# A change to a kernel

A Trainium2 kernel in Tile for eight cores. Each change is traced through the code before it is run; then its result is given, and at the end why.

## The inputs

From the reference program:

~~~python
D_MODEL = 1024
BATCH = 1
SEQ = 1024
DEPTH = 1
HEAD_DIM = 64
N_Q_HEADS = 8
N_KV_HEADS = 2
Q_PER_KV = N_Q_HEADS // N_KV_HEADS
ATTN_WIDTH = N_Q_HEADS * HEAD_DIM
KV_WIDTH = N_KV_HEADS * HEAD_DIM
WINDOW = 128
BLOCK = 128
N_BUCKETS = 32
MAX_DISTANCE = 128
SSM_HEAD_DIM = 64
SSM_HEADS = 8
SSM_GROUPS = 2
HEADS_PER_GROUP = SSM_HEADS // SSM_GROUPS
SSM_WIDTH = SSM_HEADS * SSM_HEAD_DIM
D_STATE = 128
CONV_K = 4
CHUNK = 128
XBC_WIDTH = SSM_WIDTH + 2 * SSM_GROUPS * D_STATE
MIX_WIDTH = ATTN_WIDTH + SSM_WIDTH
IN_WIDTH = ATTN_WIDTH + 2 * KV_WIDTH + SSM_WIDTH + XBC_WIDTH + SSM_HEADS
D_FF = -(-8 * D_MODEL // (3 * 256)) * 256
EPS = 1e-6
kernel_name = "hymba_swa_sink_ssd_adaln_block"
_first_inputs = setup_float32
_narrow_inputs = setup_float32
~~~

The reference program's inputs, by name, type and shape, before any split over the cores:

~~~text
x: bfloat16 [1, 1024, 1024]
c: bfloat16 [1, 1024]
ada_w: bfloat16 [1, 1024, 6144]
ada_b: bfloat16 [1, 6144]
norm1: bfloat16 [1, 1024]
w_in: bfloat16 [1, 1024, 2312]
conv_w: bfloat16 [1, 4, 1024]
conv_b: bfloat16 [1, 1024]
dt_bias: bfloat16 [1, 8]
A_log: bfloat16 [1, 8]
D_skip: bfloat16 [1, 8]
sinks: bfloat16 [1, 8]
attn_out_norm: bfloat16 [1, 512]
ssm_out_norm: bfloat16 [1, 512]
w_o: bfloat16 [1, 1024, 1024]
norm2: bfloat16 [1, 1024]
w_gate_up: bfloat16 [1, 1024, 5632]
w_down: bfloat16 [1, 2816, 1024]
rel_bias: bfloat16 [32, 8]
final_norm: bfloat16 [1024]
~~~

## The kernel

This version passes the check below. Parts that the changes do not touch are left out, as marked.

~~~python
from contextlib import ExitStack
import ml_dtypes
import numpy as np
from concourse import bass, mybir
from concourse.libnrt import (
    TRN2_NUM_CORES_PER_NODE as NODE,
    PhysicalAddress,
    get_dma_mask_from_physical,
    logical_to_physical_core_id,
)
I32 = mybir.dt.int32
BF, F16, F32 = mybir.dt.bfloat16, mybir.dt.float16, mybir.dt.float32
F = mybir.ActivationFunctionType
A = mybir.AluOpType
AX = mybir.AxisListType.X
# ... lines 16 to 35 left out
def _consts():
    bf = ml_dtypes.bfloat16
    mats = np.zeros((128, 4 * 128 + 384), np.float32)
# ... lines 39 to 49 left out
    flags = np.zeros((8, 128, 16), np.float32)
# ... lines 51 to 59 left out
        flags[r] = row
# ... lines 61 to 63 left out
def _arms(tc, engines):
    for arm in tc.SwitchCoreId(engines, n=4 * NODE):
# ... lines 66 to 69 left out
        def route(rank, base=base, n4=n4, me=me):
            to = _phys(base + rank, n4)
            pa = PhysicalAddress.from_phys(to)
            return dict(pid=pa.pnc, routing_id=pa.rid, dma_engine_mask=get_dma_mask_from_physical(me, to))
# ... lines 74 to 76 left out
def kernel(tc, ins, outs):
    nc = tc.nc
    V, S, G, T = nc.vector, nc.scalar, nc.gpsimd, nc.tensor
    mats_np, flags_np = _consts()
    mats_d = nc.inline_tensor(mats_np, name="mats_const")
    flags_d = nc.inline_tensor(flags_np, name="flags_const")
    out = outs[0]
    ins = {k: v[:] for k, v in ins.items()}
    EXPLN, TANH, SILU = "natural_log_exp_and_others", "exp_and_others", "silu_and_others"
    ET = mybir.EngineType
    es = ExitStack()
    with es:
        cp = es.enter_context(tc.sbuf_pool(name="cp", bufs=1))
        wk = es.enter_context(tc.sbuf_pool(name="wk", bufs=2))
        pp = es.enter_context(tc.psum_pool(name="pp", bufs=8))
        dp = es.enter_context(tc.tile_pool(name="dp", bufs=1, space=bass.MemoryType.DRAM))
        def ps(shape, dt=F32, name="ps"):
            return pp.tile(shape, dt, name=name, tag="b")
        def ct(shape, dt, name, tag=None):
            return cp.tile(shape, dt, name=name, tag=tag or name)
        def after(a, *bs):
            for b in bs:
                tc.add_manual_dep(
                    a.ins,
                    b.ins.name,
# ... lines 102 to 105 left out
        ag2 = ct([128, 8, 32], F32, "ag2")
        agA = ct([128, 2, 8], F32, "agA")
        agD = ct([128, 8, 4], F32, "agD")
        agT = ct([128, 8, 256], BF, "agT")
        rx = ct([128, 2, 1024], BF, "rx")
        rx2 = ct([128, 2, 1024], BF, "rx2")
        gath = ct([128, 2, 4, 1024], BF, "gath")
        cc = es.enter_context(
# ... lines 114 to 120 stand in the diff
        sems = list(cc.sems)
        sem = sems.pop
        S.preload_act_table_set(EXPLN)
        ada = ct([128, 6144], BF, "ada")
        queue = [nc.sync.dma_start(out=ada[:, 0:2048], in_=ins["ada_w"][0, :, 0:2048])]
        def ld(dst, src, depth=2, gate=None):
            d = nc.sync.dma_start(out=dst, in_=src)
            if len(queue) >= depth:
                after(d, queue[-depth])
            if gate is not None:
                after(d, gate)
            queue.append(d)
        pid = nc.sync.partition_id()
        par = pid % 2
        p0 = pid // 2
        gpar = nc.gpsimd.partition_id() % 2
        vpar = nc.vector.partition_id() % 2
# ... lines 138 to 144 stand in the diff
        nc.scalar.dma_start(out=prA[48:56, :], in_=row(ins["norm1"], 8))
        nc.scalar.dma_start(out=prA[56:64, :], in_=row(ins["norm2"], 8))
        relb = ct([33, 4], BF, "relb")
# ... lines 148 to 159 stand in the diff
        cwx = ins["conv_w"][0, :, bass.ds(gpar * 256, 256)].rearrange("k (u f) -> k u f", u=2)
        G.dma_start(out=prB[0:8, :], in_=cwx)
        cwb = ins["conv_w"][0].rearrange("k (s f) -> k s f", f=256)[:, 2:4, bass.ds(gpar * 128, 128)]
        G.dma_start(out=prB[8:16, :], in_=cwb)
        G.dma_start(out=prB[16:18, :], in_=row(ins["attn_out_norm"], 2))
        G.dma_start(out=prB[18:20, :], in_=row(ins["ssm_out_norm"], 2))
        ident = mats[:, 0:128]
        triu = mats[:, 128:256]
        anti = mats[:, 256:384]
        slow = mats[:, 384:512]
        onehot = mats[0:33, 512:896]
        ones1 = ct([1, 256], BF, "ones1")
        V.memset(ones1[:], 1.0)
        onesf = ct([128, 128], F32, "onesf")
        V.memset(onesf[:], 1.0)
        kz = ct([128, 2, 384], F16, "kz")
# ... lines 176 to 178 left out
        def rstd(dst, ms):
            n = ms.shape[-1]
            l = wk.tile([128, 4], F32, name="lnr")
            S.activation(l[:, 0:n], ms, F.Ln, bias=eps[:])
            S.activation(dst, l[:, 0:n], F.Exp, scale=-0.5)
# ... lines 184 to 194 left out
        cond = ct([128, 1], F16, "cond")
# ... lines 196 to 198 left out
        V.tensor_tensor(cond[:], ce[:], c_in[:], A.mult)
        id16 = ct([128, 128], F16, "id16")
        triuf = ct([128, 128], F32, "triuf")
        V.tensor_copy(id16[:], ident)
        pm = ps([128, 16], name="pm")
        for j in range(16):
            T.matmul(pm[:, j : j + 1], ada[:, j * 128 : j * 128 + 128], cond[:], start=True, stop=True)
        m1 = ct([128, 16], F32, "m1")
        m1_ready = V.tensor_copy(m1[:], pm[:])
        V.tensor_copy(triuf[:], triu)
        s_ = sem()
        n1 = cc.remote_dma_broadcast_einops(ag1[:], m1[:], remote_sem=s_, repeat="R p f -> S p R f")
        cc.wait_inc(s_, n1, acquire=[ag1[:]])
        win = ins["w_in"][0].rearrange("(k p) c -> p k c", p=128)
        wx = ct([128, 8, 512], BF, "wx")
# ... lines 214 to 230 stand in the diff
        ld(wo[:, 2:4, :], wov[bass.ds(par * 256 + 512, 256), :].rearrange("(t p) d -> p t d", p=128))
        wgu_in = ins["w_gate_up"][0].rearrange("(k p) c -> p k c", p=128)
        wg = ct([128, 8, 1408], BF, "wg")
        wu = ct([128, 8, 1408], BF, "wu")
        chunks = [(o, 256) for o in range(0, 1280, 256)] + [(1280, 128)]
        for o, n in chunks:
            ld(wg[:, :, o : o + n], wgu_in[:, :, bass.ds(par * 1408 + o, n)])
            ld(wu[:, :, o : o + n], wgu_in[:, :, bass.ds(par * 1408 + 2816 + o, n)])
        wd = ct([128, 11, 1024], BF, "wd")
        wdv = ins["w_down"][0].rearrange("(t p) d -> p t d", p=128)
        for o, n in ((0, 2), (2, 2), (4, 2), (6, 2), (8, 2), (10, 1)):
            ld(wd[:, o : o + n, :], wdv[:, o : o + n, :])
        fnb = ct([128, 1024], BF, "fnb")
        fn_ap = ins["final_norm"]
        ld(fnb[:], bass.AP(tensor=fn_ap.tensor, offset=fn_ap.offset, ap=[[0, 128], [1, 1024]]))
# ... lines 246 to 251 left out
        pc = ct([128, 64], F32, "pc")
# ... lines 253 to 255 left out
        pcb = ct([128, 20], F32, "pcb")
# ... lines 257 to 259 left out
        G.dma_start(out=fdr[:], in_=fb[:])
        hrow = ct([1, 16], BF, "hrow")
        for n, nm in enumerate(("dt_bias", "A_log", "D_skip", "sinks")):
            G.dma_start(out=hrow[:, 4 * n : 4 * n + 4], in_=ins[nm])
        cbr = ct([1, 512], BF, "cbr")
        G.dma_start(out=cbr[:, 0:256], in_=ins["conv_b"][:, bass.ds(gpar * 256, 256)])
        cbv = ins["conv_b"].rearrange("o (s f) -> o s f", f=256)
        G.dma_start(
            out=cbr[:, 256:512].rearrange("o (s f) -> o s f", s=2), in_=cbv[:, 2:4, bass.ds(gpar * 128, 128)]
        )
        bias = ct([128, 4, 256], BF, "bias")
        fd = fdr[:]
        win_ap = bass.AP(tensor=fd.tensor, offset=fd.offset, ap=[[1, 128], [384, 4], [1, 256]])
        G.dma_start(out=bias[:], in_=win_ap)
        sq = ct([128, 1024], BF, "sq")
        ss = ct([128, 3], F32, "ss")
# ... lines 276 to 286 stand in the diff
            V.tensor_scalar(dgx[:, t, :], ident, rs[:, t : t + 1], None, A.mult)
        mod = ct([128, 48], F32, "mod")
        a1 = ct([128, 8], F32, "a1")
        hT = ct([128, 8, 384], F16, "hT")
        pxt = []
        for k in range(8):
            p_ = ps([128, 384], name="pxt")
            for t in (1, 2, 0):
                o = t * 128
                T.matmul(p_[:, o : o + 128], xt[:, t, k * 128 : k * 128 + 128], dgx[:, t, :], start=True, stop=True)
            pxt.append(p_)
        V.tensor_reduce(mod[:, 0:16], ag1[:].rearrange("p r j -> p j r"), AX, A.add)
        V.tensor_tensor(mod[:, 0:16], mod[:, 0:16], pc[:, 0:16], A.add)
        V.scalar_tensor_tensor(a1[:], mod[:, 8:16], 1.0, pc[:, 48:56], A.add, A.mult)
        for k in range(8):
            if k % 2 == 0:
# ... lines 303 to 314 stand in the diff
                V.tensor_copy(xbT[:, u, 0:259], px[u][:])
            G.tensor_scalar(xbT[:, u, 0:3], xbT[:, u, 0:3], flags[:, 1:2], None, A.mult)
        pdt = ps([128, 8], name="pdt")
        for j in range(2):
            for k in range(8):
                T.matmul(
                    pdt[:, 4 * j : 4 * j + 4],
                    hT[:, k, 128 + j * 128 : 256 + j * 128],
                    wz[:, k, 256:260],
# ... lines 324 to 326 left out
        phb = ps([128, 16], name="phb")
        T.matmul(phb[:], ones1[:, 0:128], hrow[:], start=True, stop=True)
# ... lines 329 to 332 left out
        S.activation(ea[:], alg, F.Exp)
        def b2(ap):
            return ap.unsqueeze(1).to_broadcast([128, 2, 4])
# ... lines 336 to 338 left out
        V.tensor_tensor(jr(dtr[:]), jr(pdt[:]), b2(dtb), A.add)
        ax = ct([128, 8], F32, "ax")
        V.scalar_tensor_tensor(ax[:], dtr[:], -1.0, dtr[:], A.mult, A.max)
        S.activation(ax[:], ax[:], F.Exp, scale=-1.0)
        S.activation(ax[:], ax[:], F.Ln, bias=1.0)
        S.preload_act_table_set(TANH)
        V.tensor_scalar(cbr[:], cbr[:], 0.5, None, A.mult)
        dt_ = ct([128, 8], F32, "dt_")
# ... lines 347 to 356 stand in the diff
        acs = ct([128, 16], F32, "acs")
        V.tensor_copy(acs[:], pa[:])
# ... lines 359 to 375 stand in the diff
        nD = cc.remote_dma_broadcast_einops(agD[:], Dp[:], remote_sem=s_, repeat="R p f -> S p R f")
        cc.wait_inc(s_, nD, acquire=[agD[:]])
        dtd = ct([128, 12], F32, "dtd")
# ... lines 379 to 404 stand in the diff
        ssA = ct([128, 2], F32, "ssA")
        at = [{}, {}]
        def scores(j):
            a = at[j]
            a["mx"] = wk.tile([128, 4], F32, name="mx")
            a["esk"] = wk.tile([128, 4], F32, name="esk")
            a["rsum"] = wk.tile([128, 4], F32, name="rsum")
            a["s"] = []
            for u in range(2):
                p_ = ps([128, 2, 256], name="pscore")
                a["s"].append(p_)
                for e in range(2):
                    h = 2 * u + e
                    T.matmul(
                        p_[:, e, :],
                        qT[:, u, j * 128 : j * 128 + 128],
                        kz[:, e, j * 128 : j * 128 + 256],
                        start=True,
                        stop=False,
                    )
                    if j == 0:
                        T.matmul(p_[:, e, 0:128], anti, bias0[:, h, :], start=False, stop=False)
                        T.matmul(p_[:, e, 128:256], anti, bias[:, h, 128:256], start=False, stop=True)
                    else:
                        T.matmul(p_[:, e, :], anti, bias[:, h, :], start=False, stop=True)
        def rowmax(j):
            a = at[j]
            for u in range(2):
                V.tensor_reduce(a["mx"][:, 2 * u : 2 * u + 2], a["s"][u][:], AX, A.max)
            V.tensor_tensor(a["mx"][:], a["mx"][:], snk, A.max)
            V.tensor_tensor(a["esk"][:], snk, a["mx"][:], A.subtract)
            V.tensor_scalar(a["mx"][:], a["mx"][:], -1.0, None, A.mult)
        def probs(j):
            a = at[j]
            a["P"] = wk.tile([128, 4, 256], F16, name="Pm", tag="a")
            for h in range(4):
                S.activation(
                    a["P"][:, h, :],
                    a["s"][h // 2][:, h % 2, :],
                    F.Exp,
                    bias=a["mx"][:, h : h + 1],
                    accum_out=a["rsum"][:, h : h + 1],
                )
            S.activation(a["esk"][:], a["esk"][:], F.Exp)
        def ptrans(j):
            a = at[j]
            ppt = ps([128, 8, 128], F16, "ppt")
            for h in range(4):
                for s_ in range(2):
                    T.transpose(ppt[:, 2 * h + s_, :], a["P"][:, h, s_ * 128 : s_ * 128 + 128], id16[:])
            a["PT"] = wk.tile([128, 8, 128], F16, name="PT", tag="b")
            V.tensor_copy(a["PT"][:, 0:4, :], ppt[:, 0:4, :])
            S.activation(a["PT"][:, 4:8, :], ppt[:, 4:8, :], F.Copy)
            V.tensor_tensor(a["rsum"][:], a["rsum"][:], a["esk"][:], A.add)
            V.reciprocal(a["rsum"][:], a["rsum"][:])
        def pvalue(j):
            a = at[j]
            po = ps([128, 4, 64], name="po")
            for h in range(4):
                for s_ in range(2):
                    T.matmul(po[:, h, :], a["PT"][:, 2 * h + s_, :], vt[:, j + s_, :], start=s_ == 0, stop=s_ == 1)
            V.tensor_tensor(hv(ya[:, j, :]), po[:], b64(a["rsum"][:]), A.mult)
            sj = wk.tile([128, 256], BF, name="sj")
            S.activation(sj[:], ya[:, j, :], F.Square, scale=512 ** -0.5, accum_out=ssA[:, j : j + 1])
# ... lines 469 to 479 stand in the diff
        S.activation(Br, ptB[:], F.Copy)
        ptx = ps([128, 2, 256], BF, "ptx")
        for u in range(2):
            for j in range(2):
                T.transpose(ptx[:, j, u * 128 : u * 128 + 128], xcT[:, u, j * 128 : j * 128 + 128], ident)
# ... lines 485 to 490 stand in the diff
        Tm = ct([128, 256], BF, "Tm")
        V.tensor_copy(Tm[:], pT[:])
# ... lines 493 to 516 stand in the diff
        yd = ct([128, 2, 256], F32, "yd")
        dI = ct([128, 4, 128], BF, "dI")
        def ssd_mats(j):
# ... lines 520 to 526 stand in the diff
            T.matmul(pcb_[:], xcT[:, 2, cs], xcT[:, 3, cs], start=True, stop=True)
            cbm = wk.tile([128, 128], BF, name="cbm")
            V.tensor_tensor(cbm[:], pcb_[:], triu, A.mult)
            V.tensor_tensor(W[:, j], L[:], cbm[:].unsqueeze(1).to_broadcast([128, 4, 128]), A.mult)
        def ssd_y(j):
            py = ps([128, 256], name="py")
            for r in range(4):
                o = slice(r * 64, r * 64 + 64)
# ... lines 535 to 549 stand in the diff
        fl4 = lambda c_: flags[:, c_ : c_ + 3].unsqueeze(2).to_broadcast([128, 3, 4])
        V.tensor_tensor(De[:], agDq[:, 0:3, bass.ds(vpar, 1), :].rearrange("p q g f -> p q (g f)"), fl4(2), A.mult)
        V.tensor_tensor(De[:], De[:], fl4(5), A.add)
        V.tensor_copy(wts[:, 0], fl4(2))
        V.tensor_tensor(wts[:, 0, 1, :], wts[:, 0, 1, :], De[:, 2, :], A.mult)
        V.tensor_tensor(De[:, 1, :], De[:, 1, :], De[:, 2, :], A.mult)
        V.tensor_tensor(wts[:, 0, 0, :], wts[:, 0, 0, :], De[:, 1, :], A.mult)
        V.tensor_tensor(wts[:, 1], wts[:, 0], cd[:, 0, :].unsqueeze(1).to_broadcast([128, 3, 4]), A.mult)
        yT = ct([128, 2, 4, 128], BF, "yT")
        agTq = agT[:].rearrange("p (q g) f -> p q g f", g=2)
        def carry(j):
# ... lines 561 to 580 stand in the diff
                T.matmul(pyo[:], xcT[:, 3, cs], S0[:], start=True, stop=False)
            for q in range(3):
                T.matmul(pyo[:], xcT[:, 3, cs], mst[:, j, q, :], start=(q == 0 and j == 0), stop=q == 2)
            yg = wk.tile([128, 256], F32, name="yg", tag="c")
# ... lines 585 to 643 stand in the diff
                o = slice(hf * 512, hf * 512 + 512)
                p_ = ps([128, 512], name="pw")
# ... lines 646 to 659 stand in the diff
        def resid(j, d, a, b):
            for hf in range(2):
                o = slice(hf * 512, hf * 512 + 512)
                d[j, hf] = ps([128, 512], name="pw")
                T.matmul(d[j, hf][:], ident, a[:, o], start=True, stop=False)
# ... lines 665 to 675 stand in the diff
            dg = wk.tile([128, 128], F16, name="dg")
# ... lines 677 to 695 stand in the diff
            n = min(2, 11 - i0)
            pgu = ps([128, 2, 2, 128], name="pgu")
            for i in range(n):
                for w_, wt in ((0, wg), (1, wu)):
                    for k in range(8):
                        T.matmul(
                            pgu[:, w_, i, :],
                            wt[:, k, (i0 + i) * 128 : (i0 + i) * 128 + 128],
                            h2T[:, k, rows],
                            start=k == 0,
                            stop=k == 7,
                        )
            sg = wk.tile([128, 2, 128], F32, name="sg", tag="c")
# ... lines 709 to 728 stand in the diff
            V.scalar_tensor_tensor(yo[:, j, 0, :], pd[j, 0][:], r1[:], fnb[:, 0:512], A.mult, A.mult)
            V.tensor_tensor(yo[:, j, 1, :], yb[:], fnb[:, 512:1024], A.mult)
        ov = out[0].rearrange("(p t q) d -> t q p d", p=4, t=2, q=128)
        def gather(j, groups):
            ss_ = [sem() for _ in groups]
            for r, route, incoming in _arms(tc, [ET.Pool, ET.SP]):
                p_, g_ = r // 2, r % 2
                mine = next(i for i, q in enumerate(groups) if p_ in q)
                dst = gath[:, j, p_, g_ * 512 : g_ * 512 + 512]
                cc.remote_dma(dst, yo[:, j, g_, :], remote_sem=ss_[mine], **route(0))
                if r == 0:
                    for s_, q in zip(ss_, groups):
                        lo, hi = q[0], q[-1] + 1
# ... lines 742 to 763 stand in the diff
        ffn_up(0, 4)
        ffn_up(0, 6)
        ffn_in2(1)
        for i0 in (8, 10):
            ffn_up(0, i0)
# ... lines 769 to 783 stand in the diff
~~~

## The check

Each version is built for the chip and then run in the instruction-level simulator with its race detector on. The run must end, and the outputs must be finite and agree with the reference within bounds. A version can fail by a data race, a semaphore race, a deadlock, NaN or inf, wrong values, a read of memory that it has not written, or a refusal by the build. The simulator fills memory that was never written with NaN and refuses most reads of bytes that still belong to an earlier tile. Tile gives a tile its slot at its first write; tiles of one tag take their slots in the order in which the code first writes them, while other ready work may be reordered; a deadlock over slots is found when the kernel is built.

## Change 1, to the kernel above

~~~diff
--- before.py
+++ after.py
@@ -114,7 +114,7 @@
             tc.collective(
                 replica_groups=[list(range(8))],
                 shared_outs=[ag1[:], ag2[:], agA[:], agD[:], agT[:], rx[:], rx2[:], gath[:]],
-                sems=18,
+                sems=24,
             )
         )
         es.enter_context(tc.manual_schedule(engines={ET.PE, ET.Activation, ET.DVE, ET.Pool}))
@@ -138,7 +138,6 @@
         c_in = ct([128, 1], BF, "c_in")
         nc.scalar.dma_start(out=c_in[:], in_=ins["c"].rearrange("o (p f) -> p (o f)", f=1))
         mats = ct([128, 896], BF, "mats")
-        nc.scalar.dma_start(out=mats[:], in_=mats_d[:, :])
         row = lambda ap, n: ap.rearrange("o (r f) -> (o r) f", r=n)
         prA = ct([64, 128], BF, "prA")
         nc.scalar.dma_start(out=prA[0:48, :], in_=row(ins["ada_b"], 48))
@@ -148,12 +147,10 @@
         V.memset(relb[:], 1.0)
         nc.scalar.dma_start(out=relb[0:32, :], in_=ins["rel_bias"])
         xt = ct([128, 3, 1024], BF, "xt")
-        ld(
-            xt[:, 1:3, :],
-            ins["x"][0, bass.ds(p0 * 256, 256), :].rearrange("(t p) d -> p t d", p=128),
-            4,
-        )
-        ld(xt[:, 0, :], ins["x"][0, bass.ds((p0 * 256 + 896) % 1024, 128), :], 4)
+        ld(xt[:, 1, :], ins["x"][0, bass.ds(p0 * 256, 128), :], 8)
+        ld(xt[:, 2, :], ins["x"][0, bass.ds(p0 * 256 + 128, 128), :], 8)
+        ld(mats[:], mats_d[:, :], 8)
+        ld(xt[:, 0, :], ins["x"][0, bass.ds((p0 * 256 + 896) % 1024, 128), :], 8)
         flags = ct([128, 16], F32, "flags")
         nc.sync.dma_start(out=flags[:], in_=flags_d[bass.ds(pid, 1), :, :].rearrange("o p f -> (o p) f"))
         prB = ct([20, 128], BF, "prB")
@@ -214,17 +211,17 @@
         wq = ct([128, 8, 384], BF, "wq")
         wv = ct([128, 8, 64], BF, "wv")
         wz = ct([128, 8, 260], BF, "wz")
-        ld(wx[:, :, 0:256], win[:, :, bass.ds(par * 256 + 1280, 256)], 4)
-        ld(wx[:, :, 256:384], win[:, :, bass.ds(par * 128 + 1792, 128)], 4, gate=m1_ready)
+        ld(wx[:, :, 0:256], win[:, :, bass.ds(par * 256 + 1280, 256)], 4, gate=m1_ready)
+        ld(wx[:, :, 256:384], win[:, :, bass.ds(par * 128 + 1792, 128)], 4)
         ld(wx[:, :, 384:512], win[:, :, bass.ds(par * 128 + 2048, 128)], 3)
         ld(wz[:, :, 256:260], win[:, :, bass.ds(par * 4 + 2304, 4)], 4)
         ld(wq[:, :, 256:320], win[:, :, bass.ds(par * 64 + 512, 64)], 4)
         ld(wq[:, :, 320:384], win[:, :, bass.ds(par * 64 + 512, 64)], 4)
         ld(wq[:, :, 0:256], win[:, :, bass.ds(par * 256, 256)], 4)
+        ld(ada[:, 2048:4096], ins["ada_w"][0, :, 2048:4096], 3)
+        ld(ada[:, 4096:6144], ins["ada_w"][0, :, 4096:6144], 3)
         ld(wv[:], win[:, :, bass.ds(par * 64 + 640, 64)], 4)
         ld(wz[:, :, 0:256], win[:, :, bass.ds(par * 256 + 768, 256)], 3)
-        ld(ada[:, 2048:4096], ins["ada_w"][0, :, 2048:4096], 3)
-        ld(ada[:, 4096:6144], ins["ada_w"][0, :, 4096:6144], 3)
         wo = ct([128, 4, 1024], BF, "wo")
         wov = ins["w_o"][0]
         ld(wo[:, 0:2, :], wov[bass.ds(par * 256, 256), :].rearrange("(t p) d -> p t d", p=128))
@@ -276,11 +273,6 @@
         rs = ct([128, 3], F32, "rs")
         for t in (1, 2, 0):
             S.activation(sq[:], xt[:, t, :], F.Square, scale=1.0 / 32, accum_out=ss[:, t : t + 1])
-        diag = ct([128, 16, 128], BF, "diag")
-        for k in range(4):
-            for u in range(4):
-                c_ = 2 * k + u if u < 2 else 6 + 2 * k + u
-                V.tensor_scalar(diag[:, 4 * k + u, :], ident, pcb[:, c_ : c_ + 1], 0.5, A.mult, A.mult)
         dgx = ct([128, 3, 128], F16, "dgx")
         rstd(rs[:], ss[:])
         for t in (1, 2, 0):
@@ -303,12 +295,16 @@
                 V.tensor_scalar(hT[:, k, :], pxt[k][:], a1[:, k : k + 1], mod[:, k : k + 1], A.mult, A.add)
             else:
                 S.activation(hT[:, k, :], pxt[k][:], F.Identity, bias=mod[:, k : k + 1], scale=a1[:, k : k + 1])
+        diag = ct([128, 16, 128], BF, "diag")
+        for k in range(4):
+            for u in range(4):
+                c_ = 2 * k + u if u < 2 else 6 + 2 * k + u
+                V.tensor_scalar(diag[:, 4 * k + u, :], ident, pcb[:, c_ : c_ + 1], 0.5, A.mult, A.mult)
         xbT = ct([128, 4, 264], F16, "xbT")
         px = [ps([128, 259], name="px") for _ in range(4)]
-        for k in range(8):
-            for u in range(4):
-                T.matmul(px[u][:], wx[:, k, u * 128 : u * 128 + 128], hT[:, k, 125:384], start=k == 0, stop=k == 7)
-        for u in (2, 0, 1, 3):
+        for k, u in [(k, u) for us in ((0, 1), (2,), (3,)) for k in range(8) for u in us]:
+            T.matmul(px[u][:], wx[:, k, u * 128 : u * 128 + 128], hT[:, k, 125:384], start=k == 0, stop=k == 7)
+        for u in range(4):
             if u % 2:
                 S.activation(xbT[:, u, 0:259], px[u][:], F.Copy)
             else:
@@ -347,10 +343,29 @@
         V.scalar_tensor_tensor(dt_[:], dtr[:], 0.0, ax[:], A.max, A.add)
         dtA = ct([128, 8], F32, "dtA")
         V.scalar_tensor_tensor(jr(dtA[:]), jr(dt_[:]), -1.0, b2(ea[:]), A.mult, A.mult)
+        def b64(ap, n=4):
+            return ap.unsqueeze(2).to_broadcast([128, n, 64])
+        def hv(ap):
+            return ap.rearrange("p (r d) -> p r d", d=64)
+        xcT = ct([128, 4, 256], BF, "xcT")
+        def conv(u):
+            pcv = ps([128, 256], name="pcv")
+            T.matmul(pcv[:], cbr[:, u * 128 : u * 128 + 128], ones1[:], start=True, stop=False)
+            for k in (3, 2, 1, 0):
+                T.matmul(pcv[:], diag[:, 4 * k + u, :], xbT[:, u, k : k + 256], start=False, stop=k == 0)
+            th = wk.tile([128, 256], F32, name="th", tag="c")
+            S.activation(th[:], pcv[:], F.Tanh)
+            V.scalar_tensor_tensor(xcT[:, u, :], th[:], 1.0, pcv[:], A.add, A.mult)
         pk = ps([128, 384], name="pk")
         for k in range(8):
             T.matmul(pk[:], wq[:, k, 256:384], hT[:, k, :], start=k == 0, stop=k == 7)
         S.activation(kz[0:64, 0, :], pk[0:64, :], F.Copy)
+        V.tensor_copy(kz[64:128, 1, :], pk[64:128, :])
+        lts_t = ct([128, 2, 4, 128], F32, "lts")
+        for j in range(2):
+            for r in range(4):
+                G.tensor_scalar(lts_t[:, j, r, :], slow, dtA[:, 4 * j + r : 4 * j + r + 1], None, A.mult)
+        conv(0)
         pa = ps([128, 16], name="pa")
         T.matmul(pa[:, 0:8], triuf[:], dtA[:], start=True, stop=True)
         T.matmul(pa[:, 8:16], onesf[:], dtA[:], start=True, stop=True)
@@ -359,17 +374,11 @@
         dec = ct([128, 12], F32, "dec")
         V.tensor_tensor(dec[:, 4:12], acs[:, 8:16], acs[:, 0:8], A.subtract)
         V.tensor_tensor(dec[:, 0:4], dec[:, 4:8], acs[:, 12:16], A.add)
-        V.tensor_copy(kz[64:128, 1, :], pk[64:128, :])
+        conv(1)
         S.activation(dec[:], dec[:], F.Exp)
         ecd = ct([128, 16], F32, "ecd")
         S.activation(ecd[:], acs[:], F.Exp)
         cd = jr(ecd[:, 8:16])
-        qT = ct([128, 2, 256], F16, "qT")
-        for u in range(2):
-            pq = ps([128, 256], name="pq")
-            for k in range(8):
-                T.matmul(pq[:], wq[:, k, u * 128 : u * 128 + 128], hT[:, k, 128:384], start=k == 0, stop=k == 7)
-            S.activation(qT[:, u, :], pq[:], F.Copy, scale=0.125)
         Dp = ct([128, 4], F32, "Dp")
         V.tensor_tensor(Dp[:], cd[:, 0, :], cd[:, 1, :], A.mult)
         s_ = sem()
@@ -379,26 +388,16 @@
         V.tensor_tensor(dtd[:, 0:4], dec[:, 0:4], dt_[:, 0:4], A.mult)
         V.tensor_tensor(dtd[:, 4:8], dec[:, 8:12], dt_[:, 4:8], A.mult)
         V.tensor_tensor(dtd[:, 8:12], dec[:, 4:8], dt_[:, 0:4], A.mult)
-        lts = []
-        lts_t = ct([128, 2, 4, 128], F32, "lts")
-        for j in range(2):
-            lt = lts_t[:, j]
-            lts.append(lt)
-            for r in range(4):
-                G.tensor_scalar(lt[:, r, :], slow, dtA[:, 4 * j + r : 4 * j + r + 1], None, A.mult)
-        xcT = ct([128, 4, 256], BF, "xcT")
-        for u in (2, 0, 1, 3):
-            pcv = ps([128, 256], name="pcv")
-            T.matmul(pcv[:], cbr[:, u * 128 : u * 128 + 128], ones1[:], start=True, stop=False)
-            for k in (3, 2, 1, 0):
-                T.matmul(pcv[:], diag[:, 4 * k + u, :], xbT[:, u, k : k + 256], start=False, stop=k == 0)
-            th = wk.tile([128, 256], F32, name="th", tag="c")
-            S.activation(th[:], pcv[:], F.Tanh)
-            V.scalar_tensor_tensor(xcT[:, u, :], th[:], 1.0, pcv[:], A.add, A.mult)
-        def b64(ap, n=4):
-            return ap.unsqueeze(2).to_broadcast([128, n, 64])
-        def hv(ap):
-            return ap.rearrange("p (r d) -> p r d", d=64)
+        conv(2)
+        conv(3)
+        qT = ct([128, 2, 256], F16, "qT")
+        def qproj(u):
+            pq = ps([128, 256], name="pq")
+            for k in range(8):
+                T.matmul(pq[:], wq[:, k, u * 128 : u * 128 + 128], hT[:, k, 128:384], start=k == 0, stop=k == 7)
+            S.activation(qT[:, u, :], pq[:], F.Copy, scale=0.125)
+        qproj(0)
+        qproj(1)
         bias0 = ct([128, 4, 128], BF, "bias0")
         V.tensor_scalar(bias0[:], bias[:, :, 0:128], flags[:, 0:1], None, A.add)
         ya = ct([128, 2, 256], F16, "ya")
@@ -469,11 +468,55 @@
             s_ = sem()
             n_ = cc.remote_dma_broadcast_einops(agA[:, j, :], ssA[:, j : j + 1], remote_sem=s_, repeat="R p f -> S p (R f)")
             cc.wait_inc(s_, n_, acquire=[agA[:, j, :]])
+        def mod2_send():
+            pm2 = ps([128, 32], name="pm2")
+            for j in range(32):
+                T.matmul(pm2[:, j : j + 1], ada[:, 2048 + j * 128 : 2176 + j * 128], cond[:], start=True, stop=True)
+            m2 = ct([128, 32], F32, "m2")
+            V.tensor_copy(m2[:], pm2[:])
+            s_ = sem()
+            n2 = cc.remote_dma_broadcast_einops(ag2[:], m2[:], remote_sem=s_, repeat="R p f -> S p R f")
+            cc.wait_inc(s_, n2, acquire=[ag2[:]])
+        g16 = ct([128, 32], F16, "g16")
+        def mod2_recv():
+            V.tensor_reduce(mod[:, 16:48], ag2[:].rearrange("p r j -> p j r"), AX, A.add)
+            V.tensor_tensor(mod[:, 16:48], mod[:, 16:48], pc[:, 16:48], A.add)
+            V.tensor_copy(g16[:, 0:8], mod[:, 16:24])
+            V.tensor_copy(g16[:, 8:16], mod[:, 40:48])
+            V.scalar_tensor_tensor(g16[:, 16:24], mod[:, 32:40], 1.0, pc[:, 56:64], A.add, A.mult)
+            V.tensor_copy(g16[:, 24:32], mod[:, 24:32])
+        late = ct([128, 6, 1024], BF, "late", "ada")
+        td, yo = late[:, 0:2], late[:, 2:4].rearrange("p j (h f) -> p j h f", h=2)
+        gb = ct([128, 2, 1024], F16, "gb", "diag")
+        a2b = late[:, 4].bitcast(F16)
+        shr = late[0:1, 5].bitcast(F16)
+        def spread(n, dst, m=128):
+            for hf in range(2):
+                pg = ps([128, 512], name="pg")
+                for j in range(4):
+                    c_ = n * 8 + hf * 4 + j
+                    T.matmul(
+                        pg[0:m, j * 128 : j * 128 + 128],
+                        g16[:, c_ : c_ + 1].to_broadcast([128, m]) if m > 1 else g16[:, c_ : c_ + 1],
+                        id16[:],
+                        start=True,
+                        stop=True,
+                    )
+                S.activation(dst[:, hf * 512 : hf * 512 + 512], pg[0:m, :], F.Copy)
         mid2 = ct([128, 7, 256], BF, "mid2")
         xdt, xdec, Br = mid2[:, 0:2], mid2[:, 2:5], mid2[:, 5].rearrange("p (j f) -> p j f", j=2)
         xr = ct([128, 2, 256], BF, "xr")
         flat2 = lambda ap: ap.rearrange("p j f -> p (j f)")
-        scores(0)
+        zs = ct([128, 2, 256], F32, "zs")
+        Ez = ct([128, 2, 256], F32, "Ez")
+        def zproj(j):
+            pz = ps([128, 256], name="pz")
+            for k in range(8):
+                T.matmul(pz[:], hT[:, k, 128 + j * 128 : 256 + j * 128], wz[:, k, 0:256], start=k == 0, stop=k == 7)
+            th = wk.tile([128, 256], F32, name="th", tag="c")
+            S.activation(th[:], pz[:], F.Tanh, scale=0.5)
+            V.scalar_tensor_tensor(zs[:, j, :], th[:], 1.0, pz[:], A.add, A.mult)
+            G.tensor_tensor(hv(Ez[:, j, :]), hv(zs[:, j, :]), b64(ecd[:, 4 * j : 4 * j + 4]), A.mult)
         ptB = ps([128, 2, 128], BF, "ptB")
         for j in range(2):
             T.transpose(ptB[:, j, :], xcT[:, 2, j * 128 : j * 128 + 128], ident)
@@ -485,6 +528,7 @@
         ptxf = ptx[:].rearrange("p j f -> p (j f)")
         V.tensor_tensor(hv(flat2(xdec[:, 0:2, :])), hv(ptxf), b64(dtd[:, 0:8], 8), A.mult)
         S.activation(xr[:], ptx[:], F.Copy)
+        scores(0)
         pT = ps([128, 256], name="pT")
         for j in range(2):
             T.matmul(pT[:], Br[:, j, :], xdec[:, j, :], start=j == 0, stop=j == 1)
@@ -493,24 +537,18 @@
         s_ = sem()
         nT = cc.remote_dma_broadcast_einops(agT[:], Tm[:], remote_sem=s_, repeat="R p f -> S p R f")
         cc.wait_inc(s_, nT, acquire=[agT[:]])
-        rowmax(0)
-        probs(0)
         vt = ct([128, 3, 64], F16, "vt")
         pv = ps([128, 3, 64], name="pv")
         for t in range(3):
             for k in range(8):
                 T.matmul(pv[:, t, :], hT[:, k, t * 128 : t * 128 + 128], wv[:, k, :], start=k == 0, stop=k == 7)
+        rowmax(0)
         S.activation(vt[:], pv[:], F.Copy)
-        zs = ct([128, 2, 256], F32, "zs")
-        Ez = ct([128, 2, 256], F32, "Ez")
-        def zproj(j):
-            pz = ps([128, 256], name="pz")
-            for k in range(8):
-                T.matmul(pz[:], hT[:, k, 128 + j * 128 : 256 + j * 128], wz[:, k, 0:256], start=k == 0, stop=k == 7)
-            th = wk.tile([128, 256], F32, name="th", tag="c")
-            S.activation(th[:], pz[:], F.Tanh, scale=0.5)
-            V.scalar_tensor_tensor(zs[:, j, :], th[:], 1.0, pz[:], A.add, A.mult)
-            G.tensor_tensor(hv(Ez[:, j, :]), hv(zs[:, j, :]), b64(ecd[:, 4 * j : 4 * j + 4]), A.mult)
+        probs(0)
+        mod2_send()
+        zproj(0)
+        ptrans(0)
+        V.tensor_tensor(hv(flat2(xdt)), hv(flat2(xr[:])), b64(dt_[:], 8), A.mult)
         mid = ct([128, 3, 1024], BF, "mid", "wx")
         W = mid[:, 0].rearrange("p (j r f) -> p j r f", j=2, r=4)
         mst = mid[:, 1:3].rearrange("p j f -> p (j f)")[:, 0:1536].rearrange("p (j q f) -> p j q f", j=2, q=3)
@@ -520,7 +558,7 @@
             cs = slice(j * 128, j * 128 + 128)
             pb = ps([128, 4, 128], name="pb")
             for r in range(4):
-                T.matmul(pb[:, r, :], lts[j][:, r, :], triuf[:], start=True, stop=True)
+                T.matmul(pb[:, r, :], lts_t[:, j, r, :], triuf[:], start=True, stop=True)
             L = wk.tile([128, 4, 128], BF, name="L", tag="b")
             S.activation(L[:], pb[:], F.Exp)
             pcb_ = ps([128, 128], name="pcb")
@@ -535,15 +573,15 @@
                 T.matmul(py[:, o], W[:, j, r, :], xdt[:, j, o], start=True, stop=False)
                 T.matmul(py[:, o], dI[:, r, :], xr[:, j, o], start=False, stop=True)
             V.tensor_tensor(yd[:, j, :], py[:], zs[:, j, :], A.mult)
-        zproj(0)
-        ptrans(0)
-        V.tensor_tensor(hv(flat2(xdt)), hv(flat2(xr[:])), b64(dt_[:], 8), A.mult)
+        pvalue(0)
         ssd_mats(0)
         for r in range(4):
             V.tensor_scalar(dI[:, r, :], ident, dsk[:, r : r + 1], None, A.mult)
-        pvalue(0)
         zproj(1)
         ssd_y(0)
+        S.preload_act_table_set(EXPLN)
+        mod2_recv()
+        spread(0, gb[:, 0])
         wts = ct([128, 2, 3, 4], F32, "wts")
         De = ct([128, 3, 4], F32, "De")
         agDq = agD[:].rearrange("p (q g) f -> p q g f", g=2)
@@ -561,20 +599,7 @@
             m_ = mst[:, j].rearrange("p q (r d) -> p q r d", d=64)
             src = agTq[:, 0:3, bass.ds(vpar, 1), :].rearrange("p q g (r d) -> p q (g r) d", d=64)
             V.tensor_tensor(m_, src, wts[:, j].unsqueeze(3).to_broadcast([128, 3, 4, 64]), A.mult)
-        def attn_out(j):
-            r8 = wk.tile([128, 8], F32, name="r8")
-            V.tensor_tensor(r8[:], agA[:, j, :], flags[:, 8:16], A.mult)
-            r1 = wk.tile([128, 1], F32, name="r1")
-            V.tensor_reduce(r1[:], r8[:], AX, A.add)
-            rstd(r1[:], r1[:])
-            dg = wk.tile([128, 128], F16, name="dg")
-            V.tensor_scalar(dg[:], id16[:], r1[:], None, A.mult)
-            pt = ps([128, 2, 128], name="pty")
-            for u in range(2):
-                T.matmul(pt[:, u, :], ya[:, j, u * 128 : u * 128 + 128], dg[:], start=True, stop=True)
-            for u in range(2):
-                S.activation(yT[:, j, u, :], pt[:, u, :], F.Copy, scale=pcb[:, 16 + u : 17 + u])
-        def ssm_out(j):
+        def mixer_out(j):
             cs = slice(j * 128, j * 128 + 128)
             pyo = ps([128, 256], name="pyo")
             if j:
@@ -585,59 +610,26 @@
             V.tensor_tensor(yg[:], pyo[:], Ez[:, j, :], A.mult)
             V.tensor_tensor(yg[:], yg[:], yd[:, j, :], A.add)
             sj = wk.tile([128, 256], BF, name="sj")
-            r1 = wk.tile([128, 1], F32, name="r1s")
-            S.activation(sj[:], yg[:], F.Square, scale=1.0 / 32, accum_out=r1[:])
-            rstd(r1[:], r1[:])
+            rr = wk.tile([128, 2], F32, name="rr")
+            S.activation(sj[:], yg[:], F.Square, scale=1.0 / 32, accum_out=rr[:, 0:1])
+            r8 = wk.tile([128, 8], F32, name="r8")
+            V.tensor_tensor(r8[:], agA[:, j, :], flags[:, 8:16], A.mult)
+            V.tensor_reduce(rr[:, 1:2], r8[:], AX, A.add)
+            rstd(rr[:], rr[:])
             yn = wk.tile([128, 256], F16, name="yns")
-            V.tensor_scalar(yn[:], yg[:], r1[:], None, A.mult)
+            V.tensor_scalar(yn[:], yg[:], rr[:, 0:1], None, A.mult)
+            dg = wk.tile([128, 128], F16, name="dg")
+            V.tensor_scalar(dg[:], id16[:], rr[:, 1:2], None, A.mult)
             pt = ps([128, 2, 128], F16, "pty")
             for u in range(2):
                 T.transpose(pt[:, u, :], yn[:, u * 128 : u * 128 + 128], id16[:])
+            pt2 = ps([128, 2, 128], name="pty")
+            for u in range(2):
+                T.matmul(pt2[:, u, :], ya[:, j, u * 128 : u * 128 + 128], dg[:], start=True, stop=True)
             for u in range(2):
                 V.tensor_scalar(yT[:, j, 2 + u, :], pt[:, u, :], pcb[:, 18 + u : 19 + u], None, A.mult)
-        pm2 = ps([128, 32], name="pm2")
-        for j in range(32):
-            T.matmul(pm2[:, j : j + 1], ada[:, 2048 + j * 128 : 2176 + j * 128], cond[:], start=True, stop=True)
-        m2 = ct([128, 32], F32, "m2")
-        V.tensor_copy(m2[:], pm2[:])
-        s_ = sem()
-        n2 = cc.remote_dma_broadcast_einops(ag2[:], m2[:], remote_sem=s_, repeat="R p f -> S p R f")
-        cc.wait_inc(s_, n2, acquire=[ag2[:]])
-        scores(1)
-        ssd_mats(1)
-        carry(0)
-        rowmax(1)
-        probs(1)
-        S.preload_act_table_set(EXPLN)
-        ssm_out(0)
-        attn_out(0)
-        V.tensor_tensor(hv(xdec[:, 2, :]), hv(xr[:, 0, :]), b64(dtd[:, 8:12]), A.mult)
-        pS = ps([128, 256], name="pS")
-        T.matmul(pS[:], Br[:, 0, :], xdec[:, 2, :], start=True, stop=True)
-        S0 = ct([128, 256], BF, "S0")
-        S.activation(S0[:], pS[:], F.Copy)
-        V.tensor_reduce(mod[:, 16:48], ag2[:].rearrange("p r j -> p j r"), AX, A.add)
-        V.tensor_tensor(mod[:, 16:48], mod[:, 16:48], pc[:, 16:48], A.add)
-        a2 = ct([128, 8], F32, "a2")
-        V.scalar_tensor_tensor(a2[:], mod[:, 32:40], 1.0, pc[:, 56:64], A.add, A.mult)
-        g16 = ct([128, 16], F16, "g16")
-        V.tensor_copy(g16[:, 0:8], mod[:, 16:24])
-        V.tensor_copy(g16[:, 8:16], mod[:, 40:48])
-        gb = ct([128, 2, 1024], F16, "gb", "diag")
-        def gates(n):
-            for hf in range(2):
-                pg = ps([128, 512], name="pg")
-                for j in range(4):
-                    c_ = n * 8 + hf * 4 + j
-                    T.matmul(
-                        pg[:, j * 128 : j * 128 + 128],
-                        g16[:, c_ : c_ + 1].to_broadcast([128, 128]),
-                        id16[:],
-                        start=True,
-                        stop=True,
-                    )
-                S.activation(gb[:, n, hf * 512 : hf * 512 + 512], pg[:], F.Copy)
-        gates(0)
+            for u in range(2):
+                S.activation(yT[:, j, u, :], pt2[:, u, :], F.Copy, scale=pcb[:, 16 + u : 17 + u])
         tx = ct([128, 2, 1024], BF, "tx", "lts")
         def w_out(j):
             for hf in range(2):
@@ -646,14 +638,15 @@
                 for f in (2, 3, 0, 1):
                     T.matmul(p_[:], yT[:, j, f, :], wo[:, f, o], start=f == 2, stop=f == 1)
                 V.tensor_tensor(tx[:, j, o], p_[:], gb[:, 0, o], A.mult)
-        def swap(dst, src):
-            s_ = sem()
+        def swap(dst, src, cuts):
+            ss_ = [sem() for _ in cuts]
             for r, route, incoming in _arms(tc, [ET.Pool]):
-                cc.remote_dma(dst, src, remote_sem=s_, **route(r ^ 1))
-            cc.wait_inc(s_, 16, acquire=[dst], expected_ns=2000)
+                to = route(r ^ 1)
+                for s_, (a, b) in zip(ss_, cuts):
+                    cc.remote_dma(dst[:, a:b], src[:, a:b], remote_sem=s_, **to)
+            for s_, (a, b) in zip(ss_, cuts):
+                cc.wait_inc(s_, 16, acquire=[dst[:, a:b]], expected_ns=2000)
         x1 = ct([128, 2, 1024], F16, "x1", "mid2")
-        late = ct([128, 2, 2, 1024], BF, "late", "ada")
-        td, yo = late[:, 0], late[:, 1].rearrange("p j (h f) -> p j h f", h=2)
         h2T = ct([128, 8, 256], F16, "h2T", "wq")
         pw = {}
         fin = [{}, {}]
@@ -665,11 +658,13 @@
                 T.matmul(d[j, hf][:], ident, b[:, o], start=False, stop=False)
         def ffn_in(j):
             s2 = wk.tile([128, 2], F32, name="s2")
+            x1a = wk.tile([128, 1024], BF, name="x1a", tag="a")
+            fin[j]["x1a"] = x1a
             for hf in range(2):
                 o = slice(hf * 512, hf * 512 + 512)
                 T.matmul(pw[j, hf][:], ident, rx[:, j, o], start=False, stop=True)
-                V.tensor_copy(x1[:, j, o], pw[j, hf][:])
                 S.activation(sq[:, o], pw[j, hf][:], F.Square, scale=1.0 / 32, accum_out=s2[:, hf : hf + 1])
+                V.tensor_tensor(x1a[:, o], pw[j, hf][:], a2b[:, o], A.mult)
             r1 = wk.tile([128, 1], F32, name="r1f")
             V.tensor_tensor(r1[:], s2[:, 0:1], s2[:, 1:2], A.add)
             (rstd_v if j else rstd)(r1[:], r1[:])
@@ -677,19 +672,21 @@
             V.tensor_scalar(dg[:], id16[:], r1[:], None, A.mult)
             fin[j]["dg"] = dg
         def ffn_in2(j):
-            dg = fin[j]["dg"]
+            dg, x1a = fin[j]["dg"], fin[j]["x1a"]
+            rows = slice(j * 128, j * 128 + 128)
             for hf in range(2):
                 pt = ps([128, 4, 128], name="pth")
                 for k_ in range(4):
-                    k = hf * 4 + k_
-                    T.matmul(pt[:, k_, :], x1[:, j, k * 128 : k * 128 + 128], dg[:], start=True, stop=True)
-                for k_ in range(4):
-                    k = hf * 4 + k_
-                    o = h2T[:, k, j * 128 : j * 128 + 128]
-                    if k % 2 == 0:
-                        V.tensor_scalar(o, pt[:, k_, :], a2[:, k : k + 1], mod[:, 24 + k : 25 + k], A.mult, A.add)
-                    else:
-                        S.activation(o, pt[:, k_, :], F.Identity, bias=mod[:, 24 + k : 25 + k], scale=a2[:, k : k + 1])
+                    c_ = slice((hf * 4 + k_) * 128, (hf * 4 + k_) * 128 + 128)
+                    T.matmul(pt[:, k_, :], shr[:, c_], ones1[:, 0:128], start=True, stop=False)
+                    T.matmul(pt[:, k_, :], x1a[:, c_], dg[:], start=False, stop=True)
+                if hf:
+                    V.tensor_copy(h2T[:, 4:8, rows], pt[:])
+                else:
+                    S.activation(h2T[:, 0:4, rows], pt[:], F.Copy)
+            for hf in range(2):
+                o = slice(hf * 512, hf * 512 + 512)
+                S.activation(x1[:, j, o], pw[j, hf][:], F.Copy)
         actT = ct([128, 11, 256], BF, "actT", "hT")
         def ffn_up(j, i0):
             rows = slice(j * 128, j * 128 + 128)
@@ -709,20 +706,23 @@
             S.activation(sg[:, 0:n, :], pgu[:, 0, 0:n, :], F.Silu)
             V.tensor_tensor(actT[:, i0 : i0 + n, rows], sg[:, 0:n, :], pgu[:, 1, 0:n, :], A.mult)
         pd = {}
-        def ffn_down(j, hf):
-            o = slice(hf * 512, hf * 512 + 512)
+        def ffn_down(j, a, b):
             p_ = ps([128, 512], name="pd")
             for f in range(11):
-                T.matmul(p_[:], actT[:, f, j * 128 : j * 128 + 128], wd[:, f, o], start=f == 0, stop=f == 10)
-            V.tensor_tensor(td[:, j, o], p_[:], gb[:, 1, o], A.mult)
+                T.matmul(p_[:, 0 : b - a], actT[:, f, j * 128 : j * 128 + 128], wd[:, f, a:b], start=f == 0, stop=f == 10)
+            V.tensor_tensor(td[:, j, a:b], p_[:, 0 : b - a], gb[:, 1, a:b], A.mult)
+        def final_sum(j, cuts):
+            s2 = wk.tile([128, 4], F32, name="s2")
+            V.memset(s2[:], 0.0)
+            fin[j]["s2"] = s2
+            for n, (a, b) in enumerate(cuts):
+                dst = pd[j, a // 512][:, a % 512 : a % 512 + b - a]
+                T.matmul(dst, ident, rx2[:, j, a:b], start=False, stop=True)
+                S.activation(sq[:, a:b], dst, F.Square, scale=1.0 / 32, accum_out=s2[:, n : n + 1])
         def final(j):
-            s2 = wk.tile([128, 2], F32, name="s2")
-            for hf in range(2):
-                o = slice(hf * 512, hf * 512 + 512)
-                T.matmul(pd[j, hf][:], ident, rx2[:, j, o], start=False, stop=True)
-                S.activation(sq[:, o], pd[j, hf][:], F.Square, scale=1.0 / 32, accum_out=s2[:, hf : hf + 1])
+            s2 = fin[j]["s2"]
             r1 = wk.tile([128, 1], F32, name="r1f")
-            V.tensor_tensor(r1[:], s2[:, 0:1], s2[:, 1:2], A.add)
+            V.tensor_reduce(r1[:], s2[:], AX, A.add)
             rstd(r1[:], r1[:])
             yb = wk.tile([128, 512], BF, name="yb", tag="b")
             S.activation(yb[:], pd[j, 1][:], F.Copy, scale=r1[:])
@@ -742,22 +742,35 @@
                         n_ = sum(incoming(2 * a + b) for a in q for b in range(2))
                         cc.wait_inc(s_, n_, acquire=[gath[:, j, lo:hi]])
                         nc.sync.dma_start(out=ov[j, :, lo:hi], in_=gath[:, j, lo:hi])
+        carry(0)
+        mixer_out(0)
+        scores(1)
+        rowmax(1)
         w_out(0)
-        swap(rx[:, 0], tx[:, 0])
+        HALVES = [(0, 512), (512, 1024)]
+        swap(rx[:, 0], tx[:, 0], HALVES)
+        probs(1)
+        V.tensor_tensor(hv(xdec[:, 2, :]), hv(xr[:, 0, :]), b64(dtd[:, 8:12]), A.mult)
+        pS = ps([128, 256], name="pS")
+        T.matmul(pS[:], Br[:, 0, :], xdec[:, 2, :], start=True, stop=True)
+        S0 = ct([128, 256], BF, "S0")
+        S.activation(S0[:], pS[:], F.Copy)
+        ssd_mats(1)
+        carry(1)
         ptrans(1)
+        ssd_y(1)
         pvalue(1)
-        ssd_y(1)
-        carry(1)
-        ssm_out(1)
-        attn_out(1)
+        spread(2, a2b)
+        spread(3, shr, 1)
+        resid(0, pw, xt[:, 1, :], tx[:, 0])
+        ffn_in(0)
+        ffn_in2(0)
+        mixer_out(1)
         w_out(1)
-        resid(0, pw, xt[:, 1, :], tx[:, 0])
-        swap(rx[:, 1], tx[:, 1])
-        ffn_in(0)
+        swap(rx[:, 1], tx[:, 1], HALVES)
         S.preload_act_table_set(SILU)
-        ffn_in2(0)
         ffn_up(0, 0)
-        gates(1)
+        spread(1, gb[:, 1])
         ffn_up(0, 2)
         resid(1, pw, xt[:, 2, :], tx[:, 1])
         ffn_in(1)
@@ -769,15 +782,19 @@
         for i0 in range(0, 11, 2):
             ffn_up(1, i0)
         S.preload_act_table_set(EXPLN)
-        ffn_down(0, 0)
-        ffn_down(0, 1)
-        swap(rx2[:, 0], td[:, 0])
-        ffn_down(1, 0)
+        CUTS = [(0, 512), (512, 768), (768, 1024)]
+        for a, b in HALVES:
+            ffn_down(0, a, b)
+        swap(rx2[:, 0], td[:, 0], HALVES)
+        ffn_down(1, 0, 512)
         resid(0, pd, x1[:, 0], td[:, 0])
+        final_sum(0, HALVES)
         final(0)
-        ffn_down(1, 1)
-        swap(rx2[:, 1], td[:, 1])
+        for a, b in CUTS[1:]:
+            ffn_down(1, a, b)
         gather(0, [(0, 1, 2, 3)])
+        swap(rx2[:, 1], td[:, 1], CUTS)
         resid(1, pd, x1[:, 1], td[:, 1])
+        final_sum(1, CUTS)
         final(1)
         gather(1, [(0,), (1,), (2,), (3,)])
~~~

### Trace

1. Hunks in order.
 - `sems=18` becomes `sems=24`.
 - The `mats` load moves from the Activation queue to `ld(...)`, and the `xt` load is split into rows 1, 2 and 0, depth 8.
 - The `m1_ready` gate moves one load earlier, and the `ada` loads move before `wv`.
 - `diag` is written after `hT`, and `px` runs as (0,1), then 2, then 3.
 - `conv(u)` becomes a function, with calls interleaved with `pk`, `pa` and `dec`. `lts_t` is written earlier, and `qT` later through `qproj`.
 - `mod2_send`, `mod2_recv` and `spread` are added. `g16` has 32 columns, and `late` is `[128, 6, 1024]` under tag `ada`, holding `td`, `yo`, `a2b` and `shr`.
 - `scores(0)`, `rowmax(0)`, `zproj(0)`, `ptrans(0)` and `pvalue(0)` are reordered.
 - `attn_out` and `ssm_out` merge into `mixer_out`, and the old block from `pm2` to `gates(0)` goes, including its `ssd_mats(1)`.
 - `swap` takes cuts. `ffn_in` writes `x1a` (tag `a`), `ffn_in2` adds a rank-1 shift matmul, and `x1` is written there.
 - `ffn_down` takes a range, and `final_sum` is split out.
 - The main sequence is reordered: `w_out(0)` and its swap come before `pS`, `S0` and `ssd_mats(1)`.

2. Semaphores: are 24 enough for the printed calls? `m1` takes 1, `Dp` 1, `ssA` 2, `Tm` 1, `m2` 1. The swaps take 2+2+2+3 = 9 and the gathers 1+4 = 5. The sum is 20. Each cut has its own semaphore and one transfer, and the wait is 16 on that cut's semaphore. Closed.

3. Moved loads: `mats` is now written by an SP DMA. Its readers, such as `V.tensor_copy(id16[:], ident)`, come after the `ld` in program order, so Tile orders them through the tile's access history. The `xt` rows 1, 2 and 0 are all still loaded. Nothing is left unwritten.

4. `diag` and `conv`: the `diag` write precedes the first `conv(0)` call. `conv` reads `cbr` after its scaling by 0.5, and `xbT` after the `px` evacuation. `xcT[:, 2]` and `xcT[:, 3]` are written by `conv(2)` and `conv(3)`, before `ptB` reads `xcT[:, 2, cs]`. `gb` shares tag `diag`, 4096 bytes each. Its first write is `spread(0, gb[:, 0])`, after the last `conv`. Closed.

5. `late` in the slot of `ada`: 6 × 1024 × 2 = 12288 bytes against 6144 × 2 = 12288. The last `ada` read is in `mod2_send()`, and the first write to `late` is `spread(2, a2b)`, later on. `a2b` (row 4) and `shr` (partition 0 of row 5) do not overlap `td` (rows 0 and 1) or `yo` (rows 2 and 3). Closed.

6. The shift matmul: `T.matmul(pt[:, k_, :], shr[:, c_], ones1[:, 0:128], start=True, stop=False)` has K=1 on both operands, and `x1a` times `dg` adds to it. Does the next `k_`'s `start=True` spoil the previous group? The Trainium skill's PSUM page says `first_mm` clears bits over the bank, not data. Group `k_` is already finished when `k_+1` starts, so its sum stays. Columns 24 to 31 of `g16` hold `mod[:, 24:32]`, the old bias, and columns 16 to 23 hold the old `a2`. The values agree.

7. Other shared tags: for each, does the new order still place the older tile's last read before the newer tile's first write?
 - `x1` on `mid2`: the first write is in `ffn_in2(0)`. The last `mid2` reads are `pS` (`Br`, `xdec[:, 2]`) and `ssd_y(1)` (`xdt[:, 1]`), both called earlier. Fine.
 - `h2T` on `wq`: the last read is `qproj(1)`. Fine.
 - `actT` on `hT`: the last read is `zproj(1)`. Fine.
 - `mid` on `wx`: the `px` matmuls precede. Fine.
 - `tx` on `lts`: `tx = ct([128, 2, 1024], BF, "tx", "lts")`, with `lts_t = ct([128, 2, 4, 128], F32, "lts")`. Both need 4096 bytes, in pool `cp` with `bufs=1`, so there is one slot. This needs the call order.

8. Call order for tag `lts`. The only writer of `tx` is `V.tensor_tensor(tx[:, j, o], p_[:], gb[:, 0, o], A.mult)` in `w_out`, first reached by `w_out(0)`. The readers of `lts_t` are `T.matmul(pb[:, r, :], lts_t[:, j, r, :], triuf[:], ...)` in `ssd_mats(j)`. `ssd_mats(0)` is called well before. The old block's `ssd_mats(1)`, which preceded `w_out(0)`, is deleted. The new one stands after `w_out(0)`, `swap`, `probs(1)`, the `xdec[:, 2, :]` write, `pS` and `S0`. So the first write of `tx` comes before the last four reads of `lts_t` in the code.

9. Could the engines still slide past one another? `tx`'s first write on VectorE needs the single slot, which is released only after every accessor of `lts_t`, including the TensorE matmuls of `ssd_mats(1)`. `tc.manual_schedule(engines={ET.PE, ET.Activation, ET.DVE, ET.Pool})` keeps TensorE and VectorE in written order.
 - VectorE order: `tx[:, 0, 0:512]`, `tx[:, 0, 512:1024]`, then `V.tensor_tensor(hv(xdec[:, 2, :]), ...)`.
 - TensorE order: the two `w_out(0)` groups, then `T.matmul(pS[:], Br[:, 0, :], xdec[:, 2, :], ...)`, then the `pb` matmuls with `lts_t[:, 1, r, :]`.
 
 The `pS` matmul waits for `xdec[:, 2]`, which stands behind the `tx` write on VectorE. The `pb` matmuls stand behind `pS` on TensorE. The `tx` write waits for the `pb` matmuls to release `lts_t`. The ring is `tx` write → `pb` reads → `pS` → `xdec[:, 2]` write → `tx` write, and it closes.

10. Could it show instead as stale data or a race? That would need `tx` to get the slot while `lts_t` is still live. The slot is granted at first write and only once free, so no bytes are overwritten. The allocator cannot grant it, and the build finds the cycle.

11. Remaining places, briefly. PSUM tiles of tag `b`: the eight `pxt` can take all 8 slots; later two `pw` held across `ffn_in`/`ffn_in2`, or two `pd` from `resid`, plus at most a few short-lived tiles, need fewer than 8. Tag `a` takes `Pm`, `Pm`, `x1a`, `x1a` on two slots, and `ptrans(1)` precedes `ffn_in(0)`. In `final_sum(1, CUTS)` `s2` is zeroed first, so `[128, 4]` sums with no unwritten column. No further slot cycle here.

12. Weighing: the only fault found is the slot cycle on tag `lts`. It rests on fixed engine orders and one slot, so it does not depend on timing, and it is met when the kernel is scheduled, before any run. The forecast is a deadlock reported by the build: `tx` in `w_out(0)` waits for `lts_t`, whose last reads in `ssd_mats(1)` wait behind work that VectorE issues after `tx`.

Verdict before the run: it deadlocks (chance of passing: 3 in 100).

### Result

The version deadlocked.

~~~text
concourse.bass_interp.DeadlockException: Deadlock detected!
Tile tx_741 (needed by I-799, InstTensorTensor from kernel.py::640) is waiting for a slot of tag 'lts' of pool 'cp' (bufs=1); all of that tag's slots are held by lts_422.
If the tiles on a line above must be live at the same time, raise bufs= for their tag or give some of them another tag.
Core 0, ins I-805, InstTensorTensor from kernel.py::640 deadlocked waiting for instruction I-799, InstTensorTensor from kernel.py::640 to start in instruction I-805
Core 0, ins I-806, BassTileSwitchBlock from kernel.py::65 deadlocked waiting for instruction I-799, InstTensorTensor from kernel.py::640 to complete in instruction I-806
Core 0, ins I-806, BassTileSwitchBlock from kernel.py::65 deadlocked waiting for instruction I-805, InstTensorTensor from kernel.py::640 to complete in instruction I-806
Core 0, ins I-1831, InstRemoteWaitInc from kernel.py::648 deadlocked waiting for instruction I-1048, InstRemoteDMAHostgenTriggerAnt from kernel.py::646 to start in instruction I-1831
Core 0, ins I-1831, InstRemoteWaitInc from kernel.py::648 deadlocked waiting for instruction I-1602, InstRemoteDMAHostgenTriggerAnt from kernel.py::646 to start in instruction I-1831
~~~

## Why change 1 failed

Another version passed the same check. Against the failing version (the hunks that bear on the fault; 7 others are left out):

~~~diff
--- before.py
+++ after.py
@@ -630,7 +630,7 @@
                 V.tensor_scalar(yT[:, j, 2 + u, :], pt[:, u, :], pcb[:, 18 + u : 19 + u], None, A.mult)
             for u in range(2):
                 S.activation(yT[:, j, u, :], pt2[:, u, :], F.Copy, scale=pcb[:, 16 + u : 17 + u])
-        tx = ct([128, 2, 1024], BF, "tx", "lts")
+        tx = ct([128, 2, 1024], BF, "tx", "wz")
         def w_out(j):
             for hf in range(2):
                 o = slice(hf * 512, hf * 512 + 512)
~~~

The message says `tx_741` waits for a slot of tag 'lts' with bufs=1, held by `lts_422`. Change 1 moved `ssd_mats(1)` behind `w_out(0)` but left `tx = ct([128, 2, 1024], BF, "tx", "lts")`. The first write of `tx`, `V.tensor_tensor(tx[:, j, o], p_[:], gb[:, 0, o], A.mult)`, needs `lts_t` released. Its last reads, `T.matmul(pb[:, r, :], lts_t[:, j, r, :], triuf[:], ...)` with j=1, stand on TensorE behind `pS`. `pS` needs `xdec[:, 2, :]`, which VectorE writes after `tx`. With the written order that `manual_schedule` indicates, the ring closes. The blocked switch (I-806) and remote wait (I-1831) are likely followers, since they wait on the `tx` writes or on sends behind them.

In the kernel before change 1, `ssd_mats(1)` was called before `w_out(0)`, so the slot could be freed in time.

The repair is the line that gives `tx` tag "wz". The reads of `wz`, for `pdt` and in `zproj(0)` and `zproj(1)`, all come before `w_out(0)`. 8 × 260 × 2 = 4160 bytes hold the 4096 of `tx`. This cures the ring. The rule, one slot released only after every accessor, comes from the message and from how Tile assigns slots.

On a chip. The build stops while the instructions are being ordered, so no program exists and nothing reaches a chip.

The trace in hindsight. Steps 7 to 9 decided it: same tag, new call order, then the ring through `pS` and `xdec[:, 2]`. The message confirms the tile, the tag and the holder. The count in step 2 is right: `m1`, `Dp`, two `ssA`, `Tm` and `m2` make 6, the swaps 2+2+2+3 = 9, the gathers 1+4 = 5, and 6+9+5 = 20, within the 24. Step 9 rested on reading `manual_schedule` as written order. The result settles the doubt whether the engines could slide past. The build stopped at the deadlock, so the result does not test the values argued in steps 5, 6 and 11.

To carry over. When a change moves a block's call past another, check each single-slot tag whose old tile that block still reads: its last read must not wait, through data or the engines' written order, for the new tile's first write or for work behind it.
